# A change to a kernel

A Trainium2 kernel in raw Bass. Each change is traced through the code before it is run; then its result is given, and at the end why.

## The inputs

From the reference program:

~~~python
D_MODEL = 1024
BATCH = 1
SEQ = 256
DEPTH = 1
DEC_BATCH = 8
DEC_SEQ = 1
PAST_LEN = 2048
PAGE_SIZE = 128
N_META = 16
D_RNN = D_MODEL
N_GATE_BLOCKS = 16
GATE_BW = D_RNN // N_GATE_BLOCKS
CONV_W = 4
LRU_C = 8.0
N_HEADS = 16
HEAD_DIM = 64
N_KV = 2
GROUP = N_HEADS // N_KV
D_ATTN = N_HEADS * HEAD_DIM
D_KV = N_KV * HEAD_DIM
WINDOW = 128
BLOCK = 128
OFF_Q = D_RNN
OFF_K = OFF_Q + D_ATTN
OFF_V = OFF_K + D_KV
OFF_GR = OFF_V + D_KV
OFF_GA = OFF_GR + D_RNN
D_IN = OFF_GA + D_ATTN
D_MIX = D_RNN + D_ATTN
N_EXPERTS = 32
TOP_K = 4
D_FF = D_MODEL
SWIGLU_LIMIT = 7.0
SWIGLU_ALPHA = 1.702
MOE_BLOCK = 128
EPS = 1e-6
kernel_name = "hawk_swa_sink_moe_step"
_drawn_inputs = setup_inputs
def setup_inputs(seed: int = 0) -> dict:
    key = jax.random.key(seed)
    ks = jax.random.split(key, 28)
    f32 = jnp.float32
    def nrm(k, shape, scale):
        return jax.random.normal(k, shape, f32) * scale
    w_buf = min(WINDOW, PAST_LEN)
    a0 = jax.random.uniform(ks[15], (DEPTH, D_RNN), f32, 0.9, 0.999)
    return {
        "x_prompt": nrm(ks[0], (BATCH, SEQ, D_MODEL), 1.0),
        "x_sample": nrm(ks[1], (DEC_BATCH, DEC_SEQ, D_MODEL), 1.0),
        "cache_k": nrm(ks[2], (DEPTH, DEC_BATCH, w_buf, N_KV, HEAD_DIM), 1.0),
        "cache_v": nrm(ks[3], (DEPTH, DEC_BATCH, w_buf, N_KV, HEAD_DIM), 1.0),
        "state_conv": nrm(ks[4], (DEPTH, DEC_BATCH, CONV_W - 1, D_RNN), 1.0),
        "state_h": nrm(ks[5], (DEPTH, DEC_BATCH, D_RNN), 0.5),
        "meta_tokens": nrm(ks[6], (N_META, D_MODEL), 1.0),
        "norm_mix": 1.0 + nrm(ks[7], (DEPTH, D_MODEL), 0.02),
        "w_in": nrm(ks[8], (DEPTH, D_MODEL, D_IN), D_MODEL ** -0.5),
        "conv_w": nrm(ks[9], (DEPTH, CONV_W, D_RNN), CONV_W ** -0.5),
        "conv_b": nrm(ks[10], (DEPTH, D_RNN), 0.01),
        "w_rg": nrm(ks[11], (DEPTH, N_GATE_BLOCKS, GATE_BW, GATE_BW), GATE_BW ** -0.5),
        "b_rg": nrm(ks[12], (DEPTH, D_RNN), 0.01),
        "w_ig": nrm(ks[13], (DEPTH, N_GATE_BLOCKS, GATE_BW, GATE_BW), GATE_BW ** -0.5),
        "b_ig": nrm(ks[14], (DEPTH, D_RNN), 0.01),
        "lru_lambda": jnp.log(a0) - jnp.log1p(-a0),
        "attn_sinks": nrm(ks[16], (DEPTH, N_HEADS), 0.5),
        "w_out": nrm(ks[17], (DEPTH, D_MIX, D_MODEL), D_MIX ** -0.5),
        "norm_ffn": 1.0 + nrm(ks[18], (DEPTH, D_MODEL), 0.02),
        "w_router": nrm(ks[19], (DEPTH, D_MODEL, N_EXPERTS), D_MODEL ** -0.5),
        "b_router": nrm(ks[20], (DEPTH, N_EXPERTS), 0.01),
        "w_up": nrm(ks[21], (DEPTH, N_EXPERTS, D_MODEL, 2 * D_FF), D_MODEL ** -0.5),
        "b_up": nrm(ks[22], (DEPTH, N_EXPERTS, 2 * D_FF), 0.01),
        "w_down": nrm(ks[23], (DEPTH, N_EXPERTS, D_FF, D_MODEL), D_FF ** -0.5),
        "b_down": nrm(ks[24], (DEPTH, N_EXPERTS, D_MODEL), 0.01),
        "norm_final": 1.0 + nrm(ks[25], (D_MODEL,), 0.02),
    }
def setup_inputs(seed=0):
    import zlib
    import numpy as np
    out = dict(_drawn_inputs(seed))
    spreads = {}
    factors = {'b_rg': 25.01, 'b_ig': 12.166, 'b_up': 8.0, 'b_down': 8.0, 'norm_final': 7.877}
    for name, (base, spread) in spreads.items():
        noise = np.random.default_rng([zlib.crc32(name.encode()), seed]).standard_normal(out[name].shape)
        drawn = base * np.exp(spread * noise) if base else spread * noise
        out[name] = __import__('jax').numpy.asarray(drawn.astype(out[name].dtype))
    for name, factor in factors.items():
        out[name] = (out[name] * factor).astype(out[name].dtype)
    return out
~~~

## The kernel

This version passes the check below. Parts that the changes do not touch are left out, as marked.

~~~python
from collections import namedtuple
from contextlib import ExitStack
import numpy as np
import concourse.bass as bass
from concourse import mybir
F32 = mybir.dt.float32
BF16 = mybir.dt.bfloat16
I32 = mybir.dt.int32
U32 = mybir.dt.uint32
ALU = mybir.AluOpType
ACT = mybir.ActivationFunctionType
AX = mybir.AxisListType
P = 128
D = 1024
KB = D // P
SEQ, N_META, B_S = 256, 16, 8
L = SEQ + N_META
# ... lines 18 to 25 left out
N_HEADS, HEAD, N_KV = 16, 64, 2
GROUP = N_HEADS // N_KV
WINDOW = 128
# ... lines 29 to 31 left out
E_N, TOP_K = 32, 4
# ... lines 33 to 36 left out
CAP = 64
PAIRS = E_N // 2
ROUNDS = -(-NT // CAP)
NB = 512
RING = 8
SLOT = 4096
UP_LOADS = KB
PAIR_LOADS = UP_LOADS + KB // 2
HALF = 8
BLOCK = 2048
COLS = 256
# ... lines 48 to 54 left out
C_ID, C_IOTA = 0, P
C_KEEP = P + CAP * ROUNDS
# ... lines 57 to 69 left out
def shape_constants():
# ... lines 71 to 82 left out
    c[:, C_SEL:C_SL2] = row % E_N == np.arange(E_N)
    for kv in range(N_KV):
        head = GROUP * kv + 2 * (row[:, 0] % 64 // 16) + row[:, 0] // 64
        c[:, C_SL2 + kv] = np.array(SLOPES)[head]
        c[:, C_OH2 + N_HEADS * kv:C_OH2 + N_HEADS * (kv + 1)] = head[:, None] == np.arange(N_HEADS)
    head = row[:, 0] % N_HEADS
    c[:, C_SLD] = np.array(SLOPES)[head]
    c[:, C_OHD:C_END] = head[:, None] == np.arange(N_HEADS)
# ... lines 91 to 101 stand in the diff
RING_FROM = 2 + TRIPLE * (TURNS // PAIR_LOADS // TRIPLE)
# ... lines 103 to 115 stand in the diff
    place = next(p for p in WIDE_SLOT if WIDE_SLOT[p] == slot)
# ... lines 117 to 123 stand in the diff
sp_step gate_done gate_evac staged kc_ready decay_ready tanh_ready ix_ready var_ready
mult_ready drive_ready rnn_gated bias_step score_done biased rowmax negmax sink_exp exp_done denom rden p_scaled
pt_done pt_evac_a pt_evac_v pv_done pv_evac qd_ready dsc_done dsc_ready dst_done
q2_ready d_p_ready last_p_tr q2_p_ready d_pv_done d_pv_ready q2_pv_done q2_pv_ready sinkcol_step
x_biased x_negmax x_sink_exp x_exp x_scaled attn_gated wout_used final_added x2_ready
split_copy split_sub h2_tr logits_done negtop top_exp selb_ready rank_done flag_ready tables_ready gather_oh weight_oh
gather_done xt_ready up_done glu_ready lin_ready sig_ready gated_ready y_ready ytr_done yt_ready gwt_tr
gwt_ready yd_ready combine_done added ring_used window_stored
y_final stored router_step lru_step x_step
""".split()
def program(nc, c_in, vec_cols, x_cols, conv_states, h_states, gate_w, key_cols, cache_k, cache_v, state_conv, w_in,
# ... lines 135 to 138 left out
    with ctx:
# ... lines 140 to 144 left out
        bank = [ctx.enter_context(nc.psum_tensor(f"bank{i}", [P, NB], F32)) for i in range(8)]
        ring = sb("ring", [P, RING, SLOT])
        blocks = ring[:, 0:RING // 2, :].rearrange("p a b -> p (a b)").rearrange("p (a b) -> p a b", a=HALF)
# ... lines 148 to 150 left out
        keep = sb("keep", [P, C_KEEP])
        ident, iota = keep[:, C_ID:C_ID + P], keep[:, C_IOTA:C_KEEP]
# ... lines 153 to 156 left out
        ones = sb("ones", [P, P], BF16)
# ... lines 158 to 193 left out
        kt4, _ = at(o, [3, 4 * HEAD])
# ... lines 195 to 226 left out
        gw, sig_at = at(o, [3, P])
# ... lines 228 to 237 left out
        LG = E_N + TOP_K
        lg, o = at(sig_at, [3, LG])
        mr, o = at(o, [3, LG])
        top, o = at(o, [3, 8])
        ntop, o = at(o, [1, 4])
        tsum, o = at(o, [1, 4])
        ex, o = at(o, [3, E_N])
        selb, o = at(o, [3, E_N], BF16)
        cnt, o = at(o, [1, 4])
# ... lines 247 to 253 stand in the diff
        ones_rows = extra0[:, 0, 2 * D + NB:2 * D + NB + P]
        diag = extra0[:, 0, D + NB:2 * D + NB].rearrange("p (k c) -> p k c", k=KB)
        parts = h_tok[:, :, :].rearrange("p a d -> p (a d)").bitcast(BF16).rearrange("p (t i d) -> p t i d", t=2, i=3)
        upper = ring[:, RING // 2:RING, :].rearrange("p a b -> p (a b)")
# ... lines 258 to 269 left out
        x_raw, xn, sq, kv_t, tanh_t = a_t, b_t, xc, g_r[:, 0:2, :], g_r
# ... lines 271 to 275 left out
        def place(p):
            if p in EXTRA:
                return extra[EXTRA.index(p)], extra_full[EXTRA.index(p)]
            return ring[:, WIDE_SLOT[p], :], ring_full[WIDE_SLOT[p]]
        def msk(lo, n):
            return masks[:, lo - C_KEEP:lo - C_KEEP + n]
# ... lines 282 to 284 left out
        lg_bank = (bank[6][:, 0:E_N], bank[6][:, E_N:2 * E_N], bank[7][:, 0:E_N])
        LAST_ORDER = (0, 2, 4, 1, 3)
        def combined_bank(unit, last):
            return bank[(0, 1, 2, 3, 6)[unit] if last else 6 + unit % 2]
# ... lines 289 to 300 stand in the diff
                if n == 2:
                    eng.dma_start(sdec[:, :, :], conv_states).then_inc(s.state_loaded, 16)
                    eng.dma_start(h0[:, :, :], h_states).then_inc(s.state_loaded, 16)
                    eng.dma_start(wg[:, :, :, :], gate_w).then_inc(s.wgate_loaded, 16)
                elif n == 3:
                    eng.dma_start(masks[:, :], c_in[:, C_KEEP:C_END]).then_inc(s.tables_loaded, 16)
                    eng.dma_start(sinks[:, :], attn_sinks.to_broadcast([P, N_HEADS])).then_inc(s.tables_loaded, 16)
                elif n == 4:
                    eng.dma_start(kc_t[:, :, :], key_cols).then_inc(s.keys_loaded, 16)
                    eng.dma_start(vc[:, :, :], cache_v[0].rearrange("b r k d -> r b (k d)")).then_inc(s.cache_loaded, 16)
                elif n == HALF:
                    eng.dma_start(wr[:, :, :], w_router[0].rearrange("(k p) e -> p k e", p=P)).then_inc(s.router_loaded, 16)
                    eng.dma_start(br[:, :], b_router.to_broadcast([P, E_N])).then_inc(s.router_loaded, 16)
                elif n == 20:
                    eng.wait_ge(s.window_stored, 16 * 10)
                    eng.wait_ge(s.kd_ready, 2)
                    eng.dma_start(x_res[:, :, :], x_cols[:, :, N_META:T]).then_inc(s.x_loaded, 16)
                    eng.wait_ge(s.lru_step, 2 * KB + 3)
                    for part in range(3):
                        eng.dma_start(bias_in[E_N * part:E_N * (part + 1), 0:2 * D], b_up[0]).then_inc(s.bias_loaded, 16)
                        eng.dma_start(bias_in[E_N * part:E_N * (part + 1), 2 * D:], b_down[0]).then_inc(s.bias_loaded, 16)
# ... lines 322 to 324 left out
                if n:
                    eng.dma_start(blocks[:, trunk_slot(n), :], src).then_inc(block_full[trunk_slot(n)], 16)
                if n == 10:
                    eng.wait_ge(s.kvtok_ready, 6)
                    eng.wait_ge(s.cache_loaded, 16)
                    first = L - WINDOW - P
                    for tok, new, win in ((kt4, new_k_p, new_k_s), (vt, new_v_p, new_v_s)):
                        w = tok.rearrange("p t (k r) -> p t k r", k=N_KV)
                        out = new[0, 0]
                        for kv in range(N_KV):
                            eng.dma_start(out[0:P - first, kv, :], w[first:P, 1, kv, 0:HEAD]).then_inc(s.window_stored, 16)
                            eng.dma_start(out[P - first:WINDOW, kv, :], w[0:TAIL_P, 2, kv, 0:HEAD]).then_inc(s.window_stored, 16)
                        eng.dma_start(win[0, :, WINDOW - 1], w[TAIL_P:TAIL, 2, :, 0:HEAD]).then_inc(s.window_stored, 16)
                    eng.dma_start(vc[0:1, :, :], vt[TAIL_P:TAIL, 2, :]).then_inc(s.newkv_loaded, 16)
            half_full = (s.half_full1, s.half_full2, s.half_full3)
            def source(pq, i):
                return w_up[pq, i] if i < UP_LOADS else w_down[pq, i - UP_LOADS]
            def expert_dma(pq, i, dst, full):
                eng.dma_start(dst, source(pq, i)).then_inc(full, 16)
            def piece(pq, i, dst, full, lo, hi):
                eng.dma_start(dst[:, lo:hi], source(pq, i)[:, lo:hi]).then_inc(full, 16)
            eng.wait_ge(s.attn_gated, KB)
# ... lines 347 to 376 stand in the diff
                for n in range(TRIPLE * PAIR_LOADS):
                    eng.wait_ge(s.ring_used, TRIPLE * PAIR_LOADS * it + (WIDE_LOADS + n - NINE + 1))
                    expert_dma(TRIPLE * it + (2 + n // PAIR_LOADS), n % PAIR_LOADS, *place(nine_place(n)))
            for n in range(TURNS, TURNS + 2 * PAIR_LOADS):
                pq, i = 2 + n // PAIR_LOADS, n % PAIR_LOADS
                dst, full = place(nine_place(n))
                eng.wait_ge(s.ring_used, behind(n))
                if pq < PAIRS - 1 or i <= UP_LOADS:
# ... lines 385 to 391 left out
            eng.wait_ge(s.flag_ready, 1)
            more = eng.value_load(flag[0:1, 0:1], min_val=0, max_val=1)
            with eng.If(more > 0):
                with eng.Fori(1, ROUNDS) as rnd:
                    with eng.Fori(0, PAIRS // 2) as it:
                        for n in range(2 * PAIR_LOADS):
                            slot = n % RING
                            eng.wait_ge(s.ring_used, PAIR_LOADS * PAIRS * rnd + 2 * PAIR_LOADS * it + max(n - RING + 1, 0))
# ... lines 400 to 413 left out
        def _(eng):
            eng.memset(ones[:, :], 1.0).then_inc(s.zeroed, 1)
# ... lines 416 to 457 left out
            for i in range(3):
                eng.tensor_copy(rp[:, i, 0:3], rr[:, 0:3] if i else stat[:, 9:12]).then_inc(s.rp_step, 1)
                eng.wait_ge(s.rp_step, 3 * i + 1)
                r = slice(0, TRIO - (0, 8, 40)[i])
                eng.tensor_copy(rt[r, 0:1], rp[r, i, 2:3]).then_inc(s.rp_step, 1)
                eng.tensor_tensor(rr[:, 0:3], rr[:, 0:3] if i else stat[:, 9:12], rp[:, i, 0:3], ALU.subtract)\
                   .then_inc(s.rp_step, 1)
                eng.wait_ge(s.rp_step, 3 * i + 3)
            split(KB - 1)
# ... lines 467 to 475 stand in the diff
            eng.wait_ge(s.head_loaded0, 32)
# ... lines 477 to 484 stand in the diff
                x_scale(k)
            act(stat[:, 12:13], eps[:, :], ACT.Sqrt)
            eng.wait_ge(s.sum_done, 1)
            act(rstd_b, bank[7][:, 0:T], ACT.Sqrt, bias=eps[:, :], scale=1.0 / D).then_inc(s.root, 1)
            def evac(n, dst, **kw):
                eng.wait_ge(s.proj_done, n + 1)
                return act(dst, proj_bank(n)[:, 0:dst.shape[-1]], kw.pop("func", ACT.Copy), **kw)
# ... lines 492 to 605 left out
            def exponentials():
                for t in range(3):
                    n = P if t < 2 else TRIO
                    eng.wait_ge(s.negtop, 1)
                    act(ex[0:n, t, :], lg[0:n, t, 0:E_N], ACT.Exp, bias=ntop[0:n, t:t + 1]).then_inc(s.top_exp, 1)
            eng.wait_ge(s.zeroed, 10)
            eng.wait_ge(s.stored, 16 * 5)
            for m in range(KB):
                tb, cols, half = bank[2 + m % 2], slice(P * m, P * (m + 1)), m // (KB // 2)
# ... lines 615 to 639 left out
            def yd_copy(q, c):
                if c == 0:
                    eng.wait_ge(s.combine_done, 5 * q)
                eng.wait_ge(s.ring_used, PAIR_LOADS * q + (UP_LOADS + 2 * c + 2))
                act(yd[:, NB * c:NB * (c + 1)], bank[4 + c][:, :], ACT.Copy).then_inc(s.yd_ready, 1)
# ... lines 645 to 654 left out
            def xe_copy(q, half):
                eng.wait_ge(s.gather_done, 2 * q + (KB - 2 + half + 1))
# ... lines 657 to 660 left out
            def gwt_copy(q):
                eng.wait_ge(s.gwt_tr, q + 1)
                eng.wait_ge(s.combine_done, 5 * q)
                act(gw_t[:, 0:NT], bank[4][:, 0:NT], ACT.Copy).then_inc(s.gwt_ready, 1)
            def yt_copy(q, half):
                eng.wait_ge(s.ytr_done, 2 * q + (half + 1))
# ... lines 667 to 690 left out
            with eng.If(more > 0):
# ... lines 692 to 698 left out
                eng.wait_ge(s.ring_used, PAIR_LOADS * PAIRS * ROUNDS)
# ... lines 700 to 724 left out
        @block.tensor
        def _(eng):
            mm = eng.matmul
            def keep_warm(n, b):
# ... lines 729 to 735 stand in the diff
                mm(bank[7][:, 0:T], ones_f, ssum, start=True, stop=True).then_inc(s.sum_done, 1)
                eng.wait_ge(s.consts_loaded, 16)
            def scores(j):
                eng.wait_ge(s.proj_evac, BLK_Q + j - 1)
# ... lines 740 to 748 left out
            def p_transposes(j):
                eng.wait_ge(s.pt_evac_a, j)
                eng.wait_ge(s.pt_evac_v, j)
                for p in range(2):
                    eng.wait_ge(s.p_scaled, 2 * (2 * j + p) + 2)
                    for c in range(3):
                        tr = eng.transpose(bank[6 + p][:, P * c:P * (c + 1)], probs[:, 2 * (j % 2) + p, P * c:P * (c + 1)],
                                           ident)
                    tr.then_inc(s.pt_done, 1)
# ... lines 758 to 767 left out
            def after_kv():
                eng.wait_ge(s.kv_evac, 2)
                for i in range(2):
                    for t, (lo, n) in enumerate(TILES):
                        tr = eng.transpose(bank[6 + i][0:n, P * t:P * (t + 1)], kv_t[:, i, lo:lo + n], ident)
                    tr.then_inc(s.kv_tr, 1)
            def keys_major():
                eng.wait_ge(s.kvtok_ready, 6)
                for kv in range(N_KV):
                    for t, (lo, n) in enumerate(TILES):
                        tr = eng.transpose(bank[6 + kv][:, lo:lo + n], kt4[0:n, t, P * kv:P * (kv + 1)], ident[0:n, 0:n])
                    tr.then_inc(s.kd_tr, 1)
            def gates(j):
                eng.wait_ge(s.conv_ready, j + 1)
                eng.wait_ge(s.wgate_loaded, 16)
                if j:
                    eng.wait_ge(s.gate_evac, 3 * j)
                for g in range(2):
                    for h in range(2):
                        c, half = h if g == 0 else 1 - h, slice(64 * h, 64 * h + 64)
# ... lines 788 to 804 left out
            def sample_rows():
                eng.wait_ge(s.dsc_ready, 1)
                eng.wait_ge(s.x_biased, 2)
                eng.transpose(bank[4][:, 0:P], s_t, ident).then_inc(s.dst_done, 1)
            def sample_p():
                eng.wait_ge(s.x_scaled, 3)
                eng.transpose(bank[4][:, 0:P], p_d, ident).then_inc(s.last_p_tr, 1)
            def last_p():
# ... lines 813 to 816 left out
                tr = eng.transpose(bank[4][0:64, 3 * P:4 * P], p_2[:, P:P + 64], ident)
                tr.then_inc(s.last_p_tr, 1)
# ... lines 819 to 827 left out
            def last_pv():
                eng.wait_ge(s.d_pv_ready, 4)
                for kv in range(N_KV):
                    v = slice(HEAD * kv, HEAD * (kv + 1))
                    for p in range(2):
                        o, r = slice(64 * p, 64 * p + 64), slice(64 * p, 64 * p + 64)
                        mm(bank[4][o, 64 * kv:64 * kv + 64], vt[:, 1, v], pt_2[:, kv, r], start=True, stop=False)
                        m = mm(bank[4][o, 64 * kv:64 * kv + 64], vt[0:TAIL_P, 2, v], pt_2[0:TAIL_P, 2 + kv, r],
                               start=False, stop=True)
                m.then_inc(s.q2_pv_done, 1)
            w = blocks[:, trunk_slot(0), :].rearrange("p (k c) -> p k c", k=KB)
# ... lines 839 to 846 stand in the diff
                    eng.wait_ge(s.xn_v, (k + 1) // 2)
                else:
                    eng.wait_ge(s.xn_a, k // 2 + 1 if k < 4 else k - 1)
                for n in range(2):
                    m = mm(proj_bank(n)[:, 0:T], w[:, k, P * n:P * (n + 1)], xn[:, k, :], start=(k == 0), stop=(k == KB - 1))
# ... lines 852 to 855 left out
            for n in range(2, 2 * N_WIN):
                if n % 2 == 0:
                    g = n // 2
                    eng.wait_ge(block_full[trunk_slot(g)], 16 * (g // HALF + 1))
# ... lines 860 to 897 left out
            def out_block(m):
                n = N_WIN + m
                eng.wait_ge(block_full[trunk_slot(n)], 16 * (n // HALF + 1))
# ... lines 901 to 917 left out
                mo.then_inc(s.wout_used, 1)
            def token_rows(m):
# ... lines 920 to 928 left out
                eng.transpose(tb[0:TRIO, 2 * P:3 * P], xt[:, m % 2, 0:TRIO], ident).then_inc(s.h2_tr, 1)
# ... lines 930 to 964 left out
            eng.wait_ge(s.selb_ready, 1)
            eng.wait_ge(s.q2_pv_ready, 1)
            for t in range(3):
                m = P if t < 2 else TRIO
# ... lines 969 to 979 stand in the diff
                eng.wait_ge(s.rp_step, 9)
                mm(bank[b][:, 0:P], rt[0:TRIO, 0:1].to_broadcast([TRIO, P]), g_oh[0:TRIO, 2, :], start=True, stop=False)
                for t in range(2):
                    for i in range(3):
                        m = mm(bank[b][:, 0:P], rp[:, i, t:t + 1].to_broadcast([P, P]), g_oh[:, t, :], start=False,
                               stop=(t == 1 and i == 2))
                m.then_inc(s.rrow_done, 1)
            def gather(q, blocks, b):
                eng.wait_ge(s.gather_oh, q + 1)
                eng.wait_ge(s.split_copy, 6 * (blocks[-1] + 1))
# ... lines 990 to 997 left out
            def gather_half(q, half):
                if half == 0:
                    slot_rows(q, 2)
                gather(q, range(4 * half, 4 * half + 4), half).then_inc(s.gather_done, 1)
            def combine(q, unit, last=False):
                if unit == 0:
                    eng.wait_ge(s.gwt_ready, q + 1)
                    eng.wait_ge(s.yd_ready, 2 * q + (1 if last else 2))
                elif unit == 4 and last:
                    eng.wait_ge(s.yd_ready, 2 * q + 2)
# ... lines 1008 to 1013 left out
                else:
                    for c in range(2):
                        m = mm(b[64 * c:64 * c + 64, :], gw_t[:, 2 * P:2 * P + 64], yd[:, NB * c:NB * (c + 1)],
                               start=True, stop=True)
                m.then_inc(s.combine_done, 1)
            half_full = (s.half_full1, s.half_full2, s.half_full3)
            def y_rows(q, half):
                eng.wait_ge(s.y_ready, 4 * q + (2 * half + 2))
                for i in range(4):
# ... lines 1023 to 1028 stand in the diff
                    if n == FRONT:
                        eng.wait_ge(s.front_full, 16)
                        return front
                    dst, sem = place(wide_place(n))
                    eng.wait_ge(sem, 16 * wide_parts(wide_place(n), range(n + 1)))
                    return dst
                return full
# ... lines 1036 to 1041 stand in the diff
            def again_full(n0, it):
                def full(i):
                    slot = (n0 + i) % RING
                    eng.wait_ge(ring_full[slot], 16 * 2 * PAIR_LOADS // RING * it + 16 * (slot_parts(slot) + (n0 + i) // RING + 1))
                    return ring[:, slot, :]
                return full
            def gamma_rows(half):
                eng.wait_ge(s.gamma_ready, half + 1)
                for i in range(4):
# ... lines 1051 to 1062 stand in the diff
                else:
                    eng.wait_ge(s.y_ready, 4 * q)
                    eng.wait_ge(s.xe_ready, 2 * q)
                    biases(0, 4, 0)
                for i in FIRST_ORDER if first else range(UP_LOADS):
                    h = i // 4
# ... lines 1069 to 1074 stand in the diff
                            for e in range(2):
                                m = mm(bank[2 * h + n][64 * e:64 * e + 64, :], xe[:, k, 64 * e:64 * e + 64],
                                       w[:, kk, e, NB * n:NB * (n + 1)], start=False, stop=(k == KB - 1),
                                       skip_group_check=True)
                                if kk == 1 and n == 1 and e == 1:
# ... lines 1080 to 1104 stand in the diff
                    c, half = divmod(i, 2)
                    if c == 0:
                        eng.wait_ge(s.yt_ready, 2 * q + (half + 1))
                    w = full(UP_LOADS + i).rearrange("p (f e n) -> p f e n", f=4, e=2)
                    for f in range(4):
# ... lines 1110 to 1116 stand in the diff
                            y_rows(q, 1)
# ... lines 1118 to 1123 stand in the diff
                    if gamma and i < 2:
                        gamma_rows(i)
            pair(0, wide_full(0), True, first=True)
            pair(1, wide_full(1), True)
            with eng.Fori(0, TURNS // (TRIPLE * PAIR_LOADS)) as it:
                for v in range(TRIPLE):
                    pair(TRIPLE * it + (2 + v), nine_full(PAIR_LOADS * v, it), True)
# ... lines 1131 to 1134 left out
            eng.wait_ge(s.flag_ready, 1)
# ... lines 1136 to 1148 left out
        def _(eng):
# ... lines 1150 to 1152 left out
            def stepper(sem):
                done = 0
                def step(ins):
                    nonlocal done
                    ins.then_inc(sem, 1)
                    done += 1
                    eng.wait_ge(sem, done)
                return step
            eng.wait_ge(s.rows_loaded, 16)
            lam = vec[:, LAM:LAM + KB]
            v = [sm[:, 16 + 8 * i:24 + 8 * i] for i in range(5)]
            sp = stepper(s.sp_step)
# ... lines 1165 to 1172 stand in the diff
            eng.wait_ge(s.xr_loaded, 16)
            hi = slice(KB // 2, KB)
            eng.tensor_tensor(sq[:, hi, :], x_raw[:, hi, :], x_raw[:, hi, :], ALU.mult).then_inc(s.sq_done, 1)
            eng.wait_ge(s.sq_done, 2)
            for step, n in enumerate((KB // 2, KB // 4)):
# ... lines 1178 to 1196 left out
            def token_major():
                for i in range(2):
                    eng.wait_ge(s.kv_tr, i + 1)
                    src = bank[6 + i][:, 0:3 * P].rearrange("p (t k d) -> p t k d", t=3, k=N_KV)
                    for dup in range(2 - i):
                        dst = (kt4.rearrange("p t (k r d) -> p t k r d", k=N_KV, r=2)[:, :, :, dup, :] if i == 0
                               else vt.rearrange("p t (k d) -> p t k d", k=N_KV))
                        eng.tensor_copy(dst[:, 0:2], src[:, 0:2]).then_inc(s.kvtok_ready, 1)
                        eng.tensor_copy(dst[0:TAIL, 2], src[0:TAIL, 2]).then_inc(s.kvtok_ready, 1)
# ... lines 1206 to 1221 left out
            eng.wait_ge(s.state_loaded, 32)
# ... lines 1223 to 1244 left out
            eng.wait_ge(s.keys_loaded, 16)
            eng.tensor_copy(kc_t[:, :, 0], kv_t[:, 0, L:T]).then_inc(s.kc_ready, 1)
            eng.wait_ge(s.tables_loaded, 32)
            eng.tensor_copy(tri[:, :], msk(C_TRI, P + TRIO)).then_inc(s.tables_ready, 1)
            eng.tensor_copy(pick[:, :], masks[0:3 * E_N, C_SEL - C_KEEP:C_SEL - C_KEEP + E_N]).then_inc(s.tables_ready, 1)
            eng.wait_ge(s.tables_ready, 2)
            eng.tensor_copy(chosen[:, :].rearrange("p (e c) -> p e c", e=2),
                            pick[:, 0:2].unsqueeze(2).to_broadcast([3 * E_N, 2, CAP])).then_inc(s.tables_ready, 1)
# ... lines 1253 to 1255 left out
            for n, c in enumerate((C_OH2, C_OH2 + N_HEADS, C_OHD)):
                eng.tensor_tensor(msk(c, N_HEADS), msk(c, N_HEADS), sinks[:, :], ALU.mult).then_inc(s.sinkcol_step, 1)
                eng.wait_ge(s.sinkcol_step, 2 * n + 1)
                eng.tensor_reduce(snk[:, n:n + 1], msk(c, N_HEADS), AX.X, ALU.add).then_inc(s.sinkcol_step, 1)
            def attention_bias(j):
# ... lines 1261 to 1270 left out
                for p in range(2):
# ... lines 1272 to 1274 left out
                    eng.tensor_reduce(sm[:, col + 2:col + 3], buf[:, 0:P], AX.X, ALU.max).then_inc(s.rowmax, 1)
                    eng.tensor_reduce(sm[:, col + 3:col + 4], buf[:, P:3 * P], AX.X, ALU.max).then_inc(s.rowmax, 1)
# ... lines 1277 to 1303 left out
            def extra_bias(n, buf, width, dist, slope, scores):
# ... lines 1305 to 1308 left out
                eng.tensor_reduce(sm[:, col + 1:col + 2], buf, AX.X, ALU.max).then_inc(s.x_step, 1)
# ... lines 1310 to 1384 left out
            eng.wait_ge(s.bias_loaded, 16 * 6)
            eng.tensor_copy(bias_parts[:, :], bias_in[:, :]).then_inc(s.bias_step, 1)
            for part in range(1, 3):
                r = slice(0, E_N * (3 - part))
                eng.wait_ge(s.bias_step, 2 * part - 1)
                eng.tensor_tensor(bias_in[r, :], bias_in[r, :], bias_parts[r, :], ALU.subtract).then_inc(s.bias_step, 1)
                eng.wait_ge(s.bias_step, 2 * part)
                eng.tensor_copy(bias_parts[r, :], bias_in[r, :]).then_inc(s.bias_step, 1)
            eng.wait_ge(s.x_loaded, 16)
            eng.wait_ge(s.zeroed, 10)
            for m in range(KB):
                eng.wait_ge(s.wout_used, m + 1)
# ... lines 1397 to 1407 left out
            router_step = stepper(s.router_step)
# ... lines 1409 to 1412 left out
            eng.tensor_reduce(stat[:, 0:3], ss[:, :, :], AX.X, ALU.add).then_inc(s.sumsq, 1)
            eng.tensor_copy(lt_trio, raw_lg[:, 2 * P:NT].unsqueeze(1).to_broadcast([P, 3, B_S])).then_inc(s.lt_ready, 1)
# ... lines 1415 to 1431 left out
            eng.tensor_tensor(selb[:, :, :], lg[:, :, 0:E_N], mr[:, :, 0:E_N], ALU.not_equal).then_inc(s.selb_ready, 1)
            eng.tensor_scalar(ntop[:, 0:3], top[:, :, 0], -1.0, None, ALU.mult).then_inc(s.negtop, 1)
            eng.wait_ge(s.rank_done, 1)
# ... lines 1435 to 1440 left out
            def gather_hots(q, pq, slots):
                rk = rank_m[:, :, bass.ds(2 * pq, 2)].unsqueeze(3).to_broadcast(shape)
                if not isinstance(q, int) or q:
                    eng.wait_ge(s.gather_done, 2 * q + (KB - 2))
                    eng.wait_ge(s.weight_oh, q)
                eng.tensor_tensor(g_oh.rearrange(view, e=2), slots.unsqueeze(1).unsqueeze(1).to_broadcast(shape), rk,
                                  ALU.is_equal).then_inc(s.gather_oh, 1)
            def weight_hots(q, pq):
                wt = wts[:, :, bass.ds(2 * pq, 2)].unsqueeze(3).to_broadcast(shape)
                eng.wait_ge(s.gather_oh, q + 1)
                if not isinstance(q, int) or q:
                    eng.wait_ge(s.gwt_tr, q)
                eng.tensor_tensor(gw.rearrange(view, e=2), g_oh.rearrange(view, e=2), wt, ALU.mult)\
                   .then_inc(s.weight_oh, 1)
# ... lines 1455 to 1460 left out
            def gating(q):
                def clamp(n):
                    if n % 2 == 0:
                        eng.wait_ge(s.up_done, 2 * q + (n // 2 + 1))
                    else:
                        eng.wait_ge(s.ring_used, PAIR_LOADS * q + 4 * (n // 2 + 1))
# ... lines 1467 to 1486 left out
            def xe_scale(q, pq):
# ... lines 1488 to 1490 left out
                   .then_inc(s.xe_ready, 1)
                eng.wait_ge(s.ring_used, PAIR_LOADS * (q - 1) + (UP_LOADS + 1))
                eng.tensor_copy(chosen[:, :].rearrange("p (e c) -> p e c", e=2),
                                pick[:, bass.ds(2 * pq, 2)].unsqueeze(2).to_broadcast([3 * E_N, 2, CAP]))\
# ... lines 1495 to 1501 stand in the diff
            eng.wait_ge(s.rrow_ready, 1)
            for j in range(KB):
                eng.wait_ge(s.gather_done, j + 1)
# ... lines 1505 to 1517 left out
            eng.wait_ge(s.ring_used, FIRST_ORDER.index(FRONT) + 1)
# ... lines 1519 to 1538 left out
            for half in range(2):
                r = slice(64 * half, 64 * half + 64)
                eng.wait_ge(s.gamma_done, half + 1)
# ... lines 1542 to 1566 left out
            for step, unit in enumerate(LAST_ORDER):
# ... lines 1568 to 1577 left out
                elif step == 3:
                    eng.wait_ge(s.squares, 3 * KB + 3)
                    eng.tensor_copy(rr[0:B_S, 0:1], stat[64:TRIO, 2:3]).then_inc(s.sumsq, 1)
                    eng.tensor_copy(rr[64:TRIO, 0:1], stat[0:B_S, 2:3]).then_inc(s.sumsq, 1)
# ... lines 1582 to 1641 left out
~~~

## The check

Each version is built for the chip and then run in the instruction-level simulator with its race detector on. The run must end, and the outputs must be finite and agree with the reference within bounds. A version can fail by a data race, a semaphore race, a deadlock, NaN or inf, wrong values, a read of memory that it has not written, or a refusal by the build. The simulator fills memory that was never written with NaN and refuses most reads of bytes that still belong to an earlier tile. The race detector takes semaphore waits and drains, with what follows from them, as order. Queue order serves between TensorE's matmuls and transposes, except in the row-tile case below; on another engine it does not order a compute instruction's write after an earlier compute instruction's read, whatever the distance. It also counts as data races, when nothing orders them, two engines on one PSUM bank and 32-partition quadrant, reads included; two matmuls from different row tiles of one tiling mode into one bank and quadrant; and two Pool instructions in which different Q7 cores both read or both write the same 16 partitions, the cores being counted from each operand's start partition. A wait on an engine's compute instruction covers its earlier compute instructions. Most reads of SBUF or PSUM bytes last written under another tensor's name are refused, padding included.

## Change 1, to the kernel above

~~~diff
--- before.py
+++ after.py
@@ -91,11 +91,14 @@
     return c
 WIDE = 10
 FRONT = 3
-EXTRA = (1, 2)
-WIDE_SLOT = {0: 4, 3: 5, 4: 6, 5: 7, 6: 0, 7: 1, 8: 2, 9: 3}
+EXTRA = (2, 3)
+WIDE_SLOT = {0: 4, 1: 5, 4: 6, 5: 7, 6: 0, 7: 1, 8: 2, 9: 3}
 WIDE_LOADS = 2 * PAIR_LOADS
-HALVED = 5
-FIRST_ORDER = (0, 1, 2, 4, 3, 5, 6, 7)
+HALVED = 11
+SPLIT = 9
+FIRST_ORDER = (0, 4, 1, 5, 2, 3, 6, 7)
+RELEASED = (0, 4, 1, 5, 2, 6, 7, 8, 9, 10)
+AHEAD = (0, 4, 1)
 NINE = 9
 TRIPLE = 3
 TURNS = 4 * TRIPLE * PAIR_LOADS
@@ -103,13 +106,13 @@
 def trunk_slot(n):
     return (n + HALF - 1) % HALF
 def wide_place(n):
-    return (n - (n > FRONT)) % WIDE
+    return RELEASED.index(n) if n <= WIDE else (n - WIDE - 1) % WIDE
 def wide_before(n):
-    return n - WIDE - 1 if n - WIDE - 1 < FRONT else n - WIDE
+    return RELEASED[n - WIDE - 1] if n - WIDE - 1 < WIDE else n - WIDE
 def wide_parts(place, loads):
-    return sum(2 if WIDE < n <= WIDE + HALVED else 1 for n in loads if n != FRONT and wide_place(n) == place)
+    return sum(2 if WIDE <= n <= WIDE + HALVED else 1 for n in loads if n != FRONT and wide_place(n) == place)
 def nine_place(n):
-    return wide_place(WIDE_LOADS - WIDE + n % NINE)
+    return wide_place(WIDE_LOADS + n % NINE)
 def nine_parts(n):
     return wide_parts(nine_place(n), range(WIDE_LOADS)) + n // NINE + 1
 def slot_parts(slot):
@@ -117,7 +120,7 @@
     turns = sum(1 for n in range((PAIRS - 2) * PAIR_LOADS) if nine_place(n) == place)
     return wide_parts(place, range(WIDE_LOADS)) + turns
 SEMS = """
-head_loaded0 head_loaded1 xr_loaded x_loaded consts_loaded tables_loaded rows_loaded state_loaded wgate_loaded keys_loaded bias_loaded
+head_loaded0 head_loaded1 head_loaded2 xr_loaded x_loaded consts_loaded tables_loaded rows_loaded state_loaded wgate_loaded keys_loaded bias_loaded
 extra_full0 extra_full1 front_full gamma_done gamma_ready router_loaded cache_loaded newkv_loaded zeroed consts_set squares sumsq rp_step half_full1 half_full2 half_full3 half_used rrow_done rrow_ready xe_ready lt_ready
 root rstd_ready xn_a xn_v sq_done sq_add sum_done y_scaled inv_ready h_ready kv_evac gates_sig proj_done
 proj_evac xr_ready kv_tr kvtok_ready kd_tr kd_ready conv_step conv_ready sp_exp
@@ -247,7 +250,7 @@
         ntop, tsum = ntop[:, 0, :], tsum[:, 0, :]
         extra1, o = at(MOE, [1, SLOT])
         extra0, o = at(o, [1, SLOT])
-        extra = (extra1[:, 0, :], extra0[:, 0, :])
+        extra = (extra0[:, 0, :], extra1[:, 0, :])
         front = area[:, 0:SLOT]
         extra_full = (s.extra_full0, s.extra_full1)
         norm_b, norm_t, junk = extra0[:, 0, 0:D], extra0[:, 0, D:D + NB], extra1[:, 0, :]
@@ -289,12 +292,12 @@
         block = ctx.enter_context(nc.Block())
         @block.sync
         def _(eng):
+            head = blocks[:, trunk_slot(0), :]
             eng.dma_start(vec[:, :], vec_cols).then_inc(s.rows_loaded, 16)
-            head = blocks[:, trunk_slot(0), :]
-            for part, sem in enumerate((s.head_loaded0, s.head_loaded1)):
-                c, k = slice(2 * COLS * part, 2 * COLS * (part + 1)), slice(2 * part, 2 * part + 2)
-                eng.dma_start(head[:, c], w_in[0][:, c]).then_inc(sem, 16)
+            for k, sem in ((0, s.head_loaded0), (1, s.head_loaded1)):
                 eng.dma_start(x_raw[:, k, :], x_cols[:, k, :]).then_inc(sem, 16)
+            eng.dma_start(x_raw[:, 2:KB // 2, :], x_cols[:, 2:KB // 2, :]).then_inc(s.head_loaded2, 16)
+            eng.dma_start(head[:, 2 * COLS:4 * COLS], w_in[0][:, 2 * COLS:4 * COLS]).then_inc(s.head_loaded2, 16)
             eng.dma_start(x_raw[:, KB // 2:, :], x_cols[:, KB // 2:, :]).then_inc(s.xr_loaded, 16)
             eng.dma_start(head[:, 4 * COLS:], w_in[0][:, 4 * COLS:]).then_inc(block_full[trunk_slot(0)], 16)
             for n in range(TRUNK):
@@ -347,30 +350,39 @@
             eng.wait_ge(s.bias_step, 5)
             eng.wait_ge(s.rnn_gated, 4)
             eng.wait_ge(s.staged, 2)
-            for n in [n for n in range(WIDE + 1) if n != FRONT] + [FRONT]:
-                if n == FRONT:
-                    dst, full = front, s.front_full
-                    eng.wait_ge(s.wout_used, KB)
-                else:
+            for n in range(WIDE):
+                if n != FRONT:
                     dst, full = place(wide_place(n))
                     if wide_place(n) not in EXTRA and WIDE_SLOT[wide_place(n)] < RING // 2:
                         eng.wait_ge(s.wout_used, 2 * WIDE_SLOT[wide_place(n)] + 2)
-                expert_dma(0, n, dst, full)
+                    expert_dma(0, n, dst, full)
+            dst, full = place(wide_place(WIDE))
+            for half in range(2):
+                eng.wait_ge(s.wout_used, KB - 1 + half)
+                piece(0, WIDE, dst, full, SLOT // 2 * half, SLOT // 2 * (half + 1))
+            expert_dma(0, FRONT, front, s.front_full)
             for n in range(WIDE + 1, WIDE_LOADS):
                 dst, full = place(wide_place(n))
                 before = wide_before(n)
+                turn = FIRST_ORDER.index(before) if before < UP_LOADS else before
                 if n <= WIDE + HALVED:
-                    turn = FIRST_ORDER.index(before)
                     eng.wait_ge(s.half_used, turn - (turn > FIRST_ORDER.index(FRONT)) + 1)
                     piece(n // PAIR_LOADS, n % PAIR_LOADS, dst, full, 0, SLOT // 2)
                     eng.wait_ge(s.ring_used, turn + 1)
                     piece(n // PAIR_LOADS, n % PAIR_LOADS, dst, full, SLOT // 2, SLOT)
                 else:
-                    eng.wait_ge(s.ring_used, before + 1)
+                    eng.wait_ge(s.ring_used, turn + 1)
                     expert_dma(n // PAIR_LOADS, n % PAIR_LOADS, dst, full)
             def behind(n):
                 return WIDE_LOADS + n - (WIDE if n < NINE else NINE) + 1
             for n in range(TRIPLE * PAIR_LOADS):
+                if n == SPLIT:
+                    dst, full = place(nine_place(n))
+                    eng.wait_ge(s.half_used, PAIR_LOADS - 1 + 2)
+                    piece(2 + n // PAIR_LOADS, n % PAIR_LOADS, dst, s.half_full1, 0, SLOT // 2)
+                    eng.wait_ge(s.ring_used, behind(n))
+                    piece(2 + n // PAIR_LOADS, n % PAIR_LOADS, dst, full, SLOT // 2, SLOT)
+                    continue
                 eng.wait_ge(s.ring_used, behind(n))
                 expert_dma(2 + n // PAIR_LOADS, n % PAIR_LOADS, *place(nine_place(n)))
             with eng.Fori(1, TURNS // (TRIPLE * PAIR_LOADS)) as it:
@@ -467,9 +479,11 @@
         @block.scalar
         def _(eng):
             act = eng.activation
+            for k, sem in ((0, s.head_loaded0), (1, s.head_loaded1)):
+                c = slice(COLS * k, COLS * (k + 1))
+                eng.dma_start(blocks[:, trunk_slot(0), c], w_in[0][:, c]).then_inc(sem, 16)
             eng.wait_ge(s.consts_set, 2)
             act(stat[:, 15:16], eps[:, :], ACT.Exp)
-            eng.dma_start(keep[:, :], c_in[:, 0:C_KEEP]).then_inc(s.consts_loaded, 16)
             def x_scale(k):
                 act(xn[:, k, :], x_raw[:, k, :], ACT.Copy, scale=vec[:, NRM + k:NRM + k + 1]).then_inc(s.xn_a, 1)
             eng.wait_ge(s.rows_loaded, 16)
@@ -477,8 +491,10 @@
             x_scale(0)
             eng.wait_ge(s.sp_step, 3)
             act(sm[:, 8:16], sm[:, 0:8], ACT.Exp).then_inc(s.sp_exp, 1)
+            eng.dma_start(keep[:, :], c_in[:, 0:C_KEEP]).then_inc(s.consts_loaded, 16)
+            eng.wait_ge(s.head_loaded2, 32)
+            x_scale(2)
             eng.wait_ge(s.head_loaded1, 32)
-            x_scale(2)
             act(sq[:, 0:KB // 2, :], x_raw[:, 0:KB // 2, :], ACT.Square).then_inc(s.sq_done, 1)
             eng.wait_ge(s.xr_loaded, 16)
             for k in range(KB // 2, KB):
@@ -729,7 +745,9 @@
                 for _ in range(n):
                     mm(b[:, :], ones[:, :], ones[:, 0:1].to_broadcast([P, NB]), start=True, stop=True)
             eng.wait_ge(s.zeroed, 1)
-            keep_warm(14, bank[7])
+            for _ in range(16):
+                mm(bank[7][:, 0:8], ones[:, :], ones[:, 0:8], start=True, stop=True)
+            keep_warm(7, bank[7])
             def norm_sum():
                 eng.wait_ge(s.sq_add, 3)
                 eng.wait_ge(s.zeroed, 2)
@@ -839,8 +857,10 @@
             for k in range(KB):
                 if k == 0:
                     eng.wait_ge(s.head_loaded0, 32)
+                elif k == 1:
+                    eng.wait_ge(s.head_loaded1, 32)
                 elif k == 2:
-                    eng.wait_ge(s.head_loaded1, 32)
+                    eng.wait_ge(s.head_loaded2, 32)
                 elif k == 4:
                     eng.wait_ge(block_full[trunk_slot(0)], 16)
                 if k in (1, 3):
@@ -969,11 +989,12 @@
                 for t2 in range(t + 1):
                     k = P if t2 < 2 else B_S
                     own = tri[0:k, 0:P] if t < 2 else tri[0:k, P:P + TRIO]
-                    mm(bank[4][0:m, E_N * t:E_N * (t + 1)], own if t2 == t else ones[0:k, 0:m], selb[0:k, t2, :],
-                       start=(t2 == 0), stop=(t2 == t))
+                    mr = mm(bank[4][0:m, E_N * t:E_N * (t + 1)], own if t2 == t else ones[0:k, 0:m], selb[0:k, t2, :],
+                            start=(t2 == 0), stop=(t2 == t))
+            mr.then_inc(s.rank_done, 1)
             for t in range(3):
                 k = P if t < 2 else B_S
-                m = mm(bank[4][0:1, 3 * E_N:4 * E_N], ones[0:k, 0:1], selb[0:k, t, :], start=(t == 0), stop=(t == 2))
+                m = mm(bank[7][0:1, 0:E_N], ones[0:k, 0:1], selb[0:k, t, :], start=(t == 0), stop=(t == 2))
             m.then_inc(s.rank_done, 1)
             def slot_rows(q, b):
                 eng.wait_ge(s.gather_oh, q + 1)
@@ -1023,6 +1044,16 @@
                     tr = eng.transpose(bank[6 + half][:, P * i:P * (i + 1)],
                                        y_e[:, P * (4 * half + i):P * (4 * half + i + 1)], ident)
                 tr.then_inc(s.ytr_done, 1)
+            def turned_rows(q, first):
+                y_rows(q, 0)
+                eng.wait_ge(s.weight_oh, q + 1)
+                eng.wait_ge(s.yd_ready, 2 * q)
+                if first:
+                    eng.wait_ge(s.flag_ready, 1)
+                for t in range(3):
+                    n = P if t < 2 else B_S
+                    tr = eng.transpose(bank[4][:, P * t:P * t + n], gw[0:n, t, :], ident[0:n, 0:n])
+                tr.then_inc(s.gwt_tr, 1)
             def wide_full(q):
                 def full(i):
                     n = PAIR_LOADS * q + i
@@ -1036,6 +1067,8 @@
             def nine_full(n0, it):
                 def full(i):
                     dst, sem = place(nine_place(n0 + i))
+                    if n0 + i == SPLIT:
+                        eng.wait_ge(s.half_full1, 16)
                     eng.wait_ge(sem, 16 * TRIPLE * PAIR_LOADS // NINE * it + 16 * nine_parts(n0 + i))
                     return dst
                 return full
@@ -1051,12 +1084,14 @@
                     m = mm(bank[3][:, P * i:P * (i + 1)], ones_rows, diag[:, 4 * half + i, :], start=True, stop=True)
                 m.then_inc(s.gamma_done, 1)
             def first_rows(j):
+                if j == 1:
+                    eng.wait_ge(s.flag_ready, 1)
                 if j >= 2:
                     eng.wait_ge(s.xt_ready, j - 1)
                 gather(0, (j,), 6 + j % 2).then_inc(s.gather_done, 1)
             def pair(q, full, pipelined, first=False, last=False, gamma=False):
                 if first:
-                    keep_warm(4, bank[7])
+                    keep_warm(4, bank[5])
                     slot_rows(q, 5)
                     first_rows(0)
                     first_rows(1)
@@ -1069,6 +1104,8 @@
                     w = full(i).rearrange("p (k e c) -> p k e c", k=2, e=2)
                     for kk in range(2):
                         k = 2 * (i % 4) + kk
+                        if first and i == UP_LOADS - 1 and kk:
+                            turned_rows(q, first)
                         if first and h == 0:
                             eng.wait_ge(s.xt_ready, k + 1)
                         for n in range(2):
@@ -1080,25 +1117,17 @@
                                     m.then_inc(s.ring_used, 1)
                                 elif k == KB - 1 and e == 1:
                                     m.then_inc(s.up_done, 1)
-                                elif first and i != FRONT and n == 1 and e == 1:
+                                elif (i != FRONT if first else i == 0) and n == 1 and e == 1:
                                     m.then_inc(s.half_used, 1)
-                        if first and h == 0 and k < 3:
-                            first_rows(2 * k + 2)
-                            first_rows(2 * k + 3)
+                    if first and i in AHEAD:
+                        first_rows(2 * AHEAD.index(i) + 2)
+                        first_rows(2 * AHEAD.index(i) + 3)
                     if pipelined and not first and 1 <= i <= 5:
                         combine(q - 1, i - 1)
-                    if i == UP_LOADS - 2:
-                        if pipelined and not first:
+                    if i == UP_LOADS - 2 and not first:
+                        if pipelined:
                             eng.wait_ge(s.added, 5 * q)
-                        y_rows(q, 0)
-                        eng.wait_ge(s.weight_oh, q + 1)
-                        eng.wait_ge(s.yd_ready, 2 * q)
-                        if first:
-                            eng.wait_ge(s.flag_ready, 1)
-                        for t in range(3):
-                            n = P if t < 2 else B_S
-                            tr = eng.transpose(bank[4][:, P * t:P * t + n], gw[0:n, t, :], ident[0:n, 0:n])
-                        tr.then_inc(s.gwt_tr, 1)
+                        turned_rows(q, first)
                 eng.wait_ge(s.gwt_ready, q + 1)
                 biases(4, 6, 4)
                 for i in range(4):
@@ -1110,7 +1139,7 @@
                         if last and i and f == 2:
                             if i == 2:
                                 combine(q, 0, True)
-                            eng.wait_ge(half_full[i - 1], 16)
+                            eng.wait_ge(half_full[i - 1], 32 if i == 1 else 16)
                         if last and i == 3 and f == 3:
                             eng.wait_ge(s.front_full, 32)
                         if i == 0 and f == 3:
@@ -1118,6 +1147,8 @@
                         for e in range(2):
                             m = mm(bank[4 + c][64 * e:64 * e + 64, :], y_t[:, 4 * half + f, 64 * e:64 * e + 64],
                                    w[:, f, e, :], start=False, stop=(half == 1 and f == 3), skip_group_check=True)
+                        if first and f == 1:
+                            m.then_inc(s.half_used, 1)
                     m.then_inc(s.ring_used, 1)
                     if i in (1, 2) and pipelined and not last:
                         gather_half(q + 1, i - 1)
@@ -1165,8 +1196,7 @@
             sp(eng.tensor_scalar(v[0], lam, -1.0, None, ALU.mult))
             sp(eng.tensor_tensor(v[1], v[0], lam, ALU.min))
             sp(eng.tensor_copy(sm[:, 0:8], v[1]))
-            for part, sem in enumerate((s.head_loaded0, s.head_loaded1)):
-                k = 2 * part + 1
+            for k, sem in ((1, s.head_loaded1), (3, s.head_loaded2)):
                 eng.wait_ge(sem, 32)
                 eng.tensor_scalar(xn[:, k, :], x_raw[:, k, :], vec[:, NRM + k:NRM + k + 1], None, ALU.mult)\
                    .then_inc(s.xn_v, 1)
@@ -1495,7 +1525,8 @@
                    .then_inc(s.xe_ready, 1)
             first = iota[:, 0:CAP]
             gather_hots(0, 0, first)
-            router_step(eng.tensor_reduce(cnt[0:1, 0, 0:1], bank[4][0:1, 3 * E_N:4 * E_N], AX.X, ALU.max))
+            eng.wait_ge(s.rank_done, 2)
+            router_step(eng.tensor_reduce(cnt[0:1, 0, 0:1], bank[7][0:1, 0:E_N], AX.X, ALU.max))
             eng.tensor_scalar(flag[:, :], cnt[0:1, 0, 0:1], float(CAP), None, ALU.is_gt).then_inc(s.flag_ready, 1)
             eng.wait_ge(s.rrow_done, 1)
             eng.tensor_copy(rrow, bank[5][:, 0:P]).then_inc(s.rrow_ready, 1)
~~~

### Trace

1. The hunks, in order.
- Constants: `EXTRA`, `WIDE_SLOT`, `HALVED`, `SPLIT`, `FIRST_ORDER`, `RELEASED`, `AHEAD`.
- Placement: `wide_place`, `wide_before`, `wide_parts`, `nine_place`.
- One more semaphore, `head_loaded2`; the `extra` tuple is swapped.
- SP: head loads split differently, load 10 in two pieces, more halved loads, turn load 9 split over `half_full1` and `full`.
- ACT: two head DMAs added, the `keep` DMA moved later, `x_scale(2)` moved.
- PE: different warm-up, head waits, rank/count matmuls (count now in bank 7), `turned_rows`, `nine_full`, `first_rows(1)` wait, `keep_warm` in bank 5, `half_used` increments, last-pair wait of 32.
- DVE: head waits, and the count read from bank 7 after `rank_done` 2.

2. Head loads. `head_loaded0` receives 16 from SP (x k=0) and 16 from ACT (weight columns 0:256). `head_loaded1` receives the same for k=1. `head_loaded2` receives x 2:4 and columns 512:1024. Each wait is for 32, the whole total, so no partial completion can satisfy it. PE waits for semaphore 0 at k=0, 1 at k=1, 2 at k=2 (covering k=3), and `block_full` at k=4. DVE takes k=1 after semaphore 1 and k=3 after 2. ACT scales 0, then 2 after semaphore 2, and squares `0:KB // 2` only after semaphore 1 as well. PE at k=2 needs `xn_a` 2, which is the second scale. Closed.

3. The `keep` DMA now follows `wait_ge(s.sp_step, 3)`. DVE reaches step 3 after `rows_loaded` alone, and PE waits `consts_loaded` in `norm_sum`. There is no cycle. The small warm-up matmuls read `ones` after `zeroed` 1 and write bank 7 in PE order before `norm_sum`. The named semaphores come to about 138, plus 16 for blocks and ring, of the 256 on the core, of which some are reserved.

4. Places. Loads 0,4,1,5,2,6,7,8,9,10 take places 0..9. Destinations: 0 slot 4, 4 slot 5, 1 extra0, 5 extra1, 2 slot 6, 6 slot 7, 7 slot 0, 8 slot 1, 9 slot 2, 10 slot 3. All are distinct. Later loads use `(n - 11) % 10`: 11 at place 0, 14 at 3, 20 at 9, 21 at 0, 23 at 2. `wide_before`: 11→0, 12→4, 17→7, 20→10, 21→11, 23→13, each the previous owner of the place.

5. Could load 10 overwrite trunk weights? Slot 3 is blocks 6 and 7. The passing rule `2 * slot + 2` frees slot 3 at 8, and the first piece (block 6) now waits for 7. A slot is two blocks of 2048, and the printed rule for slot 2 at 6 agrees with block m being freed at m+1. `trunk_slot(N_WIN + m)` equals m only if N_WIN is 1 modulo 8; its value is left out, but `2 * s + 2` for every lower slot is tight only with that mapping. The second piece waits for 8, and `front` follows it on SP. `wide_parts` counts load 10 as two, matching the two pieces.

6. `half_used` in pair 0: up loads except FRONT give 7 increments in order 0,4,1,5,2,6,7; the four down loads give one each at f=1, total 11. Waits: n=11 (before 0, turn 0) 1; n=15 (before 2, turn 4) 5; n=16 (before 6, turn 6) 6-1+1=6; n=17 7; n=18 (before 8) 8; n=21 (before 11) 11. All name the right matmul. In up weights the first SLOT/2 is kk=0, and in down weights it is f=0,1, so that half is no longer read. The second halves wait for `ring_used` turn+1, and every load including FRONT increments it. The parts for 11..21 are 2 each: place 0 needs 1, then 3, then 5, all met.

7. Turns. `nine_place(n)` is `(13 + n % 9) % 10`: places 3..9,0,1. Place 2 is left out, and it is extra0 after the tuple swap, as it was before. Its last wide load is still 23, so `diag`, `ones_rows` and `norm_b` keep their free area. `behind(0)` = 15, owner 14 at place 3; `behind(8)` = 23, owner 22 at place 1; `behind(9)` = 25, owner 24. All correct.

8. The split turn load 9. Its first half waits for `half_used` 13. Pair 0 gives 11, pair 1 at i=0 gives 12, pair 2 at i=0 gives 13. That last one is load 24, the owner of place 3. The second half waits for `ring_used` 25. PE for index 9 waits `half_full1` 16 and the full semaphore with `nine_parts(9)`, one increment per turn load; the second piece supplies it. Later trips load whole, and `half_full1` stays at 16.
Could the last pair's increment confuse that wait? Its load is released only by late `ring_used` values, after PE has passed the loop. The last pair then needs 32, total of both. SP lines 385 to 391 are left out; the old wait of 16 fixes their share.

9. extra1 was place 1 and is now place 3. In the last pair, index 162 (162 % 9 = 0, i=6) uses it, where index 161 (i=5) did. `junk` in the final stage follows combined output, which PE issues from down load i=2 onward, later in order than i=6. The uses of `junk` themselves are left out. Extra loads before pair 0 carry the same waits as before, with the same two regions. The later-round ring waits compute from the same functions, and slot 5 maps to place 1, which is among the nine.

10. Order in pair 0. `first_rows` 0,1 precede; after i=0 come rows 2,3; after 4 rows 4,5; after 1 rows 6,7. Load 0 needs `xt_ready` 2, load 1 needs 4, load 2 needs 6, load 3 needs 8: all already gathered. Loads 4 and 5 skip the wait as h=1, yet use k 0,1 and 2,3, already waited for by 0 and 1; 6 and 7 follow 2 and 3. DVE gating of bank 0 waits `up_done`, and load 3 precedes 7, so increment 1 is half 0. Bank 1's printed clamp of 4 would be early, but `FIRST_ORDER.index(FRONT) + 1` = 6 stands before it, after load 3.

11. `turned_rows` now comes inside load 7 between kk=0 and kk=1. `y_rows(0, 0)` needs `y_ready` 2, the half-0 outputs, obtainable as formerly before load 7. Bank 6 was emptied under `xt_ready` 8. Bank 4 is protected by `flag_ready`, a later DVE instruction than its rank read. Banks 2 and 3 are untouched, so their open accumulation survives. `gwt_tr` is still emitted before `up_done` 2, so no new cycle appears. Other pairs call it where the old code stood, after `added`.

12. Count in bank 7. The PE write follows `selb_ready`, which DVE derives from logits, including bank 7's. DVE may read rank in bank 4 at `rank_done` 1 while PE writes bank 7: different banks. DVE reads bank 7 after 2, and both increments come from PE in order. The next bank 7 writer is `first_rows(1)`, gated by `flag_ready` 1. DVE reaches the flag before `rrow_done`, needing `gather_hots(0, 0)` and `rank_done` 2, which PE posts before `first_rows(1)`, so there is no deadlock. `keep_warm(4, bank[5])` cannot touch the count; `slot_rows` overwrites bank 5 with start. Earlier readers of bank 5 are left out; the router chain behind `selb_ready` and the wait for `q2_pv_ready` cover the trunk and attention chain.

13. Weighing. No count disagrees, and every moved load finds its place's previous owner released. The riskiest new access is the first half of turn load 9, closed by `eng.wait_ge(s.half_used, PAIR_LOADS - 1 + 2)`; next is the count in bank 7, closed by the `flag_ready` wait in `first_rows(1)`. What remains is in left-out lines on bank 5 and `junk`. The forecast is a pass.

Verdict before the run: it passes the check (chance of passing: 83 in 100).

### Result

The version passed the check. It also gave the right result on a Trainium2 chip.

## Why change 1 passed

A near version failed with a data race:

~~~text
RaceCondition: Single-core race (core 0)
READ(ring) without proper synchronization with prior op WRITE(ring) that updates half_full1 to 32, but this READ only waited on half_full1 >= 16. The prior op is SDMA packets on HWDGE queue of SP (qSPDynamicHW) engines 0,1,2,3,4,5,6,7,8,9,10,11,12,13,14,15 (#261 on engine 0).
Prior Instruction I-624 :  SP DMACopy out=[dt.float32@ring_set+2048:[[32768, 128], [1, 2048]]] in=[dt.float32@in_w_down_set+31983616:[[4096, 128], [1, 2048]]] queue=qSPDynamicHW mode=Copy oob_is_err=True cce_op=AluOpType.bypass single_packet=False ant_dge_precooked=True  update:S[half_full1]+=16
[cut]
~~~

From that version to this one:

~~~diff
--- before.py
+++ after.py
@@ -1140,5 +1140,5 @@
                             if i == 2:
                                 combine(q, 0, True)
-                            eng.wait_ge(half_full[i - 1], 16)
+                            eng.wait_ge(half_full[i - 1], 32 if i == 1 else 16)
                         if last and i == 3 and f == 3:
                             eng.wait_ge(s.front_full, 32)
~~~

The easiest place to break was `half_full1`, which this change gives a second job. SP now posts 16 on it for the first half of turn load 9 (`piece(2 + n // PAIR_LOADS, n % PAIR_LOADS, dst, s.half_full1, 0, SLOT // 2)`), while the last pair already used it for half of a down load.

PE passes `eng.wait_ge(s.half_full1, 16)` at SPLIT long before the last pair, and nothing clears the semaphore. A last-pair wait for 16 is then already met and orders nothing. The line that keeps it right is `eng.wait_ge(half_full[i - 1], 32 if i == 1 else 16)`.

The near version kept 16. Its message names a write that "updates half_full1 to 32" and a read that "only waited on half_full1 >= 16". Source offset 31983616 is 61 × 524288 + 2048: pair 15, down load 1, columns 2048 up, which are f = 2 and 3. The reader is likely PE's matmul at i = 1, f = 2; the message does not name it.

The kernel before the change was safe with 16 because no turn load touched `half_full1`. The rule, from the code and the message: a wait on a reused count, where it alone is to order the access, must be for at least the total including its own increment. The first wait stays exact, since the last pair's piece is released only by later `ring_used` values.

The trace in hindsight. The forecast was right. Step 8 decided it: it asked whether the two uses of `half_full1` could be confused, and found that the last pair "needs 32, total of both". The near version's run confirms that for the reader. The result settles the doubts left on unprinted lines: the last pair's SP pieces and their share of 16 (step 8), the value of `N_WIN` behind the slot 3 release (step 5), the uses of `junk` in extra1 (step 9), and the earlier readers of bank 5 (step 12). Step 13 ranked the free side of load 9 and the bank 7 count as riskiest; the near failure lay on the full side, which step 8 had closed.

To carry over. When a DMA completion semaphore that served one load, and that nothing clears, is given a second load of 16 earlier in the program, raise by the added 16 every wait for the later load that alone is to order its access; the earlier wait stays exact if the later load cannot start before it is passed.
